# A change to a kernel

A Trainium2 kernel in raw Bass. Each change is traced through the code before it is run; then its result is given, and at the end why.

## The inputs

From the reference program:

~~~python
D_MODEL = 1024
BATCH = 1
SEQ = 256
DEPTH = 2
CHUNK = 64
LOOKBACK_CHUNKS = 8
BAND = (LOOKBACK_CHUNKS + 1) * CHUNK
N_MIXERS = 2
N_HEADS = 16
HEAD_DIM = D_MODEL // N_HEADS
MAX_REL = 128
N_REL = 2 * MAX_REL + 1
SSM_GROUP = 16
SSM_GROUPS = D_MODEL // SSM_GROUP
SSM_STATE = 64
DT_MIN = 1e-3
DT_MAX = 1e-1
N_EXPERT_GROUPS = 4
EXPERTS_PER_GROUP = 8
N_EXPERTS = N_EXPERT_GROUPS * EXPERTS_PER_GROUP
TOP_K = 2
D_EXPERT = D_MODEL // 4
RMS_EPS = 1e-6
NEG_BIG = -1e30
kernel_name = "interleaved_chunkattn_s5_hiermoe"
_drawn_inputs = setup_inputs
def setup_inputs(seed: int = 0) -> dict:
    key = jax.random.key(seed)
    ks = jax.random.split(key, 24)
    n_attn = (DEPTH + 1) // 2
    n_ssm = DEPTH // 2
    D, F = D_MODEL, D_EXPERT
    nrm = jax.random.normal
    f32 = jnp.float32
    log_step = jax.random.uniform(ks[5], (n_ssm, SSM_GROUPS), f32,
                                  float(np.log(DT_MIN)), float(np.log(DT_MAX)))
    lam_im_base = jnp.pi * jnp.arange(SSM_STATE, dtype=f32)
    return {
        "x": nrm(ks[0], (BATCH, SEQ, D), f32),
        "norm_mix": 1.0 + 0.02 * nrm(ks[1], (DEPTH, D), f32),
        "norm_ffn": 1.0 + 0.02 * nrm(ks[2], (DEPTH, D), f32),
        "norm_final": 1.0 + 0.02 * nrm(ks[3], (D,), f32),
        "attn_w_qkv": nrm(ks[4], (n_attn, D, 3 * D), f32) * D ** -0.5,
        "attn_w_o": nrm(ks[6], (n_attn, D, D), f32) * D ** -0.5,
        "attn_rel_bias": 0.1 * nrm(ks[7], (n_attn, N_HEADS, N_REL), f32),
        "ssm_lambda_re": -0.5 + 0.01 * nrm(ks[8], (n_ssm, SSM_GROUPS, SSM_STATE), f32),
        "ssm_lambda_im": lam_im_base + 0.01 * nrm(ks[9], (n_ssm, SSM_GROUPS, SSM_STATE), f32),
        "ssm_log_step": log_step,
        "ssm_b_re": nrm(ks[10], (n_ssm, SSM_GROUPS, SSM_STATE, SSM_GROUP), f32) * (2 * SSM_GROUP) ** -0.5,
        "ssm_b_im": nrm(ks[11], (n_ssm, SSM_GROUPS, SSM_STATE, SSM_GROUP), f32) * (2 * SSM_GROUP) ** -0.5,
        "ssm_c_re": nrm(ks[12], (n_ssm, SSM_GROUPS, SSM_GROUP, SSM_STATE), f32) * SSM_STATE ** -0.5,
        "ssm_c_im": nrm(ks[13], (n_ssm, SSM_GROUPS, SSM_GROUP, SSM_STATE), f32) * SSM_STATE ** -0.5,
        "ssm_d": nrm(ks[14], (n_ssm, D), f32),
        "ssm_w_out": nrm(ks[15], (n_ssm, D, 2 * D), f32) * D ** -0.5,
        "moe_w_group_router": nrm(ks[16], (DEPTH, D, N_EXPERT_GROUPS), f32) * D ** -0.5,
        "moe_b_group_router": 0.01 * nrm(ks[17], (DEPTH, N_EXPERT_GROUPS), f32),
        "moe_w_expert_router": nrm(ks[18], (DEPTH, N_EXPERT_GROUPS, D, EXPERTS_PER_GROUP), f32) * D ** -0.5,
        "moe_b_expert_router": 0.01 * nrm(ks[19], (DEPTH, N_EXPERT_GROUPS, EXPERTS_PER_GROUP), f32),
        "moe_w_gate": nrm(ks[20], (DEPTH, N_EXPERTS, D, F), f32) * D ** -0.5,
        "moe_w_up": nrm(ks[21], (DEPTH, N_EXPERTS, D, F), f32) * D ** -0.5,
        "moe_w_down": nrm(ks[22], (DEPTH, N_EXPERTS, F, D), f32) * F ** -0.5,
    }
def setup_inputs(seed=0):
    import zlib
    import numpy as np
    out = dict(_drawn_inputs(seed))
    spreads = {}
    factors = {}
    for name, (base, spread) in spreads.items():
        noise = np.random.default_rng([zlib.crc32(name.encode()), seed]).standard_normal(out[name].shape)
        drawn = base * np.exp(spread * noise) if base else spread * noise
        out[name] = __import__('jax').numpy.asarray(drawn.astype(out[name].dtype))
    for name, factor in factors.items():
        out[name] = (out[name] * factor).astype(out[name].dtype)
    return out
~~~

## The kernel

This version passes the check below. Parts that the changes do not touch are left out, as marked.

~~~python
from contextlib import ExitStack
import numpy as np
import concourse.bass as bass
from concourse import mybir
F32 = mybir.dt.float32
F32R = mybir.dt.float32r
I32 = mybir.dt.int32
ALU = mybir.AluOpType
ACT = mybir.ActivationFunctionType
AX = mybir.AxisListType
P = 128
D = 1024
T = 256
TT = T // P
KT = D // P
H, HD = 16, 64
HP = H // 2
CH = 64
MAXREL = 128
NREL = 2 * MAXREL + 1
G, GC, NS = 64, 16, 64
ST = G * NS // P
NCH = T // CH
EG, EPG = 4, 8
E = EG * EPG
F = D // 4
FT = F // P
CAP = 64
WINDOWS = T // CAP
QUAD = 4
QS = QUAD * CAP
NQ = E // QUAD
NR = EG + E
EPS = 1e-6
NEG = -1e30
RING = 4
SLOT = 3 * D * F // P
REV = 2 * T - 1 - P
WCOL = D // RING
HPS = WCOL // P
UNITS = 6
GU = 2 * D * F // P
WARM = {"start": 6, "norm": 7, "choice": 5, "ranks": 2, "state-space norm": 8, "last loads": 3}
TURNS = (2, 4)
def trunk_program(nc, a, out):
    ctx = ExitStack()
    with ctx:
        base = (nc.sbuf_base + 63) // 64 * 64
        where = [base]
        def fixed(name, shape, dt=F32):
            n = int(np.prod(shape[1:])) * 4
            t = nc.alloc_sbuf_tensor_at(name, shape, dt, offset=where[0])
            where[0] += (n + 63) // 64 * 64
            return t
        def sem(name):
            return ctx.enter_context(nc.semaphore(name))
# ... lines 57 to 68 left out
        before = fixed("before", [P, P])
# ... lines 70 to 86 left out
        def at(name, shape, off, dt=F32):
            return nc.alloc_sbuf_tensor_at(name, shape, dt, offset=arena + 4 * off)
        qk = at("qk", [P, 2, 4, T], 0)
        v = at("v", [P, 2, TT, WCOL], 2048)
        oT = at("oT", [P, KT, T], 3072)
# ... lines 92 to 126 left out
        def down_banks(r):
            return slice(2, 4) if r else slice(6, 8)
        def glu_bank(u):
            return (6, 7, 0, 1, 2, 3, 6, 7)[u]
        ps = ctx.enter_context(nc.psum_tensor("ps", [P, 8, 512], F32))
        rev_dram = nc.dram_tensor("rev_bias", (H, REV), F32).ap()
# ... lines 133 to 149 left out
        s_done, nmax_ready, exp_done, p_ready, pt_done, pt_evac_a = (
            sem(n) for n in ("s_done", "nmax_ready", "exp_done", "p_ready", "pt_done", "pt_evac_a"))
        o_done, o_evac = sem("o_done"), sem("o_evac")
        proj_done, proj_added = sem("proj_done"), sem("proj_added")
# ... lines 154 to 190 left out
        def full_before(layer):
            return 48 + 16 + layer * (NQ * 32 + 32)
# ... lines 193 to 195 left out
            def __init__(self, eng, s, start=0):
                self.eng, self.s, self.start, self.n = eng, s, start, 0
            def __call__(self, ins):
                self.n += 1
                ins.then_inc(self.s, 1)
                self.eng.wait_ge(self.s, self.start + self.n)
        @block.sync
        def _(sp):
# ... lines 204 to 207 left out
            def load_qkv(s):
                for i in range(3):
                    sp.dma_start(ring[:, s, :].rearrange("p (i k n) -> p i k n", i=3, k=KT)[:, i],
                                 wqkv[:, :, i * D + s * WCOL:i * D + (s + 1) * WCOL]).then_inc(slot_full[s], 16)
            load_qkv(0)
            sp.wait_ge(rev_stored, 16)
# ... lines 214 to 244 left out
            def gate_up(layer, e, s, full):
                for i, w in enumerate((wg, wu)):
                    src = w[:, bass.ds(E * layer + e, 1), :].rearrange("p o n -> p (o n)")
                    sp.dma_start(ring[:, s, i * n_mat:(i + 1) * n_mat], src).then_inc(full[s], 16)
            def down(layer, e, s, full):
                src = wd[:, bass.ds(E * layer + e, 1), :].rearrange("p o n -> p (o n)")
                sp.dma_start(ring[:, s, GU:SLOT], src).then_inc(full[s], 16)
            def experts(layer):
                S = main[layer]
# ... lines 254 to 265 left out
                R = more[layer]
# ... lines 267 to 276 left out
            for s in range(RING):
                sp.wait_ge(slot_free[s], 1)
                sp.dma_start(ring[:, s, 0:KT * WCOL].rearrange("p (k n) -> p k n", k=KT),
                             wo[:, :, s * WCOL:(s + 1) * WCOL]).then_inc(slot_full[s], 16)
                down(0, s, s, down_full)
            experts(0)
# ... lines 283 to 297 left out
        def _(pool):
            pc = Chain(pool, pool_chain)
            def load_normw(i):
                pool.wait_ge(xn_ready, 2 * i)
                pool.dma_start(normw[:], norms[i].rearrange("(o d) -> o d", o=1).to_broadcast([P, D]))\
                    .then_inc(normw_loaded, 16)
            G_ = nc.gpsimd
            def discretise():
# ... lines 306 to 309 left out
                def by_group(ap):
                    return ap.rearrange("s (g p) -> s g p", g=2)
# ... lines 312 to 317 left out
                MAGIC = float(1.5 * 2 ** 23)
# ... lines 319 to 327 left out
                PI = float(np.nextafter(np.float32(np.pi), np.float32(0)))
                pc(G_.tensor_scalar(d[:, 6, :], ang, -PI, PI, ALU.max, ALU.min))
                pc(G_.tensor_scalar(t2, d[:, 6, :], 0.0, -2.0, ALU.min, ALU.mult))
                pc(G_.tensor_tensor(t1, d[:, 6, :], t2, ALU.add))
                G_.tensor_scalar(d[:, 7, :], t1, -1.0, float(np.pi / 2), ALU.mult, ALU.add).then_inc(ang_ready, 1)
                pool.wait_ge(ang_sin, 1)
                pool.wait_ge(step_exp, 2)
# ... lines 335 to 340 left out
                pc(G_.tensor_tensor(t2, li, li, ALU.mult))
                G_.tensor_tensor(den, t1, t2, ALU.add).then_inc(den_ready, 1)
                pool.wait_ge(inv_ready, 1)
                pc(G_.tensor_tensor(t1, nre, lr, ALU.mult))
# ... lines 345 to 429 left out
            for o in range(KT):
                pool.wait_ge(z_ready, o + 1)
                def by_tile(ap):
                    return ap.rearrange("p (k j t) -> p j k t", k=NCH, t=CH)
# ... lines 434 to 448 left out
                pool.wait_ge(q4_ready, o + 1)
                nc.gpsimd.tensor_tensor(q1, q1, q4[:], ALU.add).then_inc(q_ready, 1)
            pool.wait_ge(bu_used, 2 * KT)
            pool.wait_ge(z_ready, KT)
# ... lines 453 to 455 left out
        def _(act):
# ... lines 457 to 461 left out
            def norm_root(i):
                act.wait_ge(ms_ready, i + 1)
                nc.scalar.activation(small[:, 2, :], small[:, 1, :], ACT.Sqrt).then_inc(rms_ready, 1)
            def turn_evac(i):
                for g in range(4):
                    act.wait_ge(tr_done, 4 * i + g + 1)
                    tt, half = divmod(g, 2)
                    nc.scalar.copy(xnT[:, 4 * half:4 * half + 4, tt * P:(tt + 1) * P],
                                   ps[:, g % 2, :].rearrange("p (k t) -> p k t", k=4))\
                      .then_inc(tr_evac, 1)
            norm_root(0)
            turn_evac(0)
            def evac_qkv(u):
                s, c = divmod(u, UNITS)
                act.wait_ge(qkv_done, u + 1)
                src = ps[:, u % 3, 0:WCOL]
                dst = qk[:, s % 2, c, :] if c < 4 else v[:, s % 2, c - 4, :]
                if c < HPS:
                    dst = dst.rearrange("p (t q) -> p t q", t=TT)
                    src = src.rearrange("p (t q) -> p t q", t=TT)[:, :, ::-1]
                nc.scalar.copy(dst, src).then_inc(qkv_evac, 1)
            def exps(hp):
                act.wait_ge(nmax_ready, hp + 1)
                for h in range(2):
                    for qt in range(2):
                        w = slice(0, P) if qt == 0 else slice(P, 3 * P)
                        sl = s_sb[:, hp % 2, h, w]
                        nc.scalar.activation(sl, sl, ACT.Exp, bias=stat[:, 0, hp % 2, h, qt:qt + 1],
                                             accum_out=stat[:, 1, hp % 2, h, qt:qt + 1]).then_inc(exp_done, 1)
            def evac_pT(hp):
                act.wait_ge(pt_done, hp + 1)
                nc.scalar.copy(pT[:], ps[:, 5:7, 0:3 * P]).then_inc(pt_evac_a, 1)
            def evac_o(hp):
                act.wait_ge(o_done, hp + 1)
                nc.scalar.copy(oT[:, hp, :].rearrange("p (t q) -> p t q", t=TT),
                               ps[:, 7, 0:T].rearrange("p (t q) -> p t q", t=TT)[:, :, ::-1]).then_inc(o_evac, 1)
# ... lines 498 to 517 left out
            def take_gathered(S, n, us):
                for u in us:
                    act.wait_ge(S.gath_done, 4 * n + u + 1)
                    nc.scalar.copy(xg[:, 2 * u:2 * u + 2, :], ps[:, u % 2, :].rearrange("p (c s) -> p c s", c=2))\
                      .then_inc(S.xg_evac, 1)
            def take_turned(S, n):
                act.wait_ge(S.turn_done, n + 1)
                nc.scalar.copy(pickT[:], ps[:, 5, :].rearrange("p (r t) -> p r t", r=2)).then_inc(S.pt_evac, 1)
# ... lines 526 to 544 left out
            def moe_start(S, n):
                take_gathered(S, n, range(4))
                take_turned(S, n)
            def layer_moe(layer):
                i = 2 * layer + 1
                norm_root(i)
                turn_evac(i)
                for tt in range(TT):
                    act.wait_ge(xn_ready, 2 * i + tt + 1)
                    nc.scalar.copy(xh[:, tt, :], xn[:, tt, :]).then_inc(xh_ready, 1)
                act.wait_ge(logit_done, layer + 1)
                nc.scalar.copy(logT[0:NR, :], ps[0:NR, 2, 0:T]).then_inc(logit_evac, 1)
                act.wait_ge(glog_ready, layer + 1)
                nc.scalar.activation(gexp[:], gexp[:], ACT.Exp).then_inc(gexp_done, 1)
                act.wait_ge(e2_ready, layer + 1)
                nc.scalar.activation(small[:, 9, :], small[:, 8, :], ACT.Exp).then_inc(e2_done, 1)
                moe_start(main[layer], 0)
                with act.Fori(0, NQ - 1) as it:
                    moe_act(main[layer], it, False)
                moe_act(main[layer], NQ - 1, True)
                act.wait_ge(count_ready, layer + 1)
                most = act.value_load(count_i[0:1, layer:layer + 1], min_val=0, max_val=T)
                with act.If(most > CAP):
                    with act.Fori(0, WINDOWS - 1) as w:
                        moe_start(more[layer], w * NQ)
                        with act.Fori(0, NQ - 1) as it:
                            moe_act(more[layer], w * NQ + it, False)
                        moe_act(more[layer], w * NQ + NQ - 1, True)
                act.nop()
# ... lines 574 to 576 left out
            def gelu(o):
                act.wait_ge(gelu_in, o + 1)
                nc.scalar.activation(yT[:, o, :], yb[:, o % 2, :], ACT.Gelu_apprx_tanh).then_inc(gelu_done, 1)
            def gate(u):
                act.wait_ge(glu_done, u + 1)
                if u >= 2:
                    act.wait_ge(glu_added, u - 1)
                nc.scalar.activation(sig[:, u % 2, :], ps[:, glu_bank(u), WCOL:2 * WCOL], ACT.Sigmoid).then_inc(sig_done, 1)
            for o in range(KT):
                gelu(o)
            for u in range(2 * RING):
                gate(u)
            layer_moe(1)
            norm_root(4)
        @block.vector
        def _(dve):
            lk = Chain(dve, dve_chain)
            V = nc.vector
            def norm(i):
                ss, ms, rt, r0, t0, t1, rs = (small[:, j, :] for j in (0, 1, 2, 3, 4, 5, 6))
                for tt in range(TT):
                    lk(V.tensor_tensor_reduce(out=xn[:, tt, :], in0=x[:, tt, :], in1=x[:, tt, :], scale=1.0, scalar=0.0,
                                              op0=ALU.mult, op1=ALU.add, accum_out=ss[:, tt:tt + 1]))
                V.tensor_scalar(ms, ss, 1.0 / D, EPS, ALU.mult, ALU.add).then_inc(ms_ready, 1)
                dve.wait_ge(rms_ready, i + 1)
                lk(V.reciprocal(r0, rt))
                lk(V.tensor_tensor(t0, r0, r0, ALU.mult))
                lk(V.tensor_tensor(t1, t0, ms, ALU.mult))
                lk(V.tensor_scalar(t0, t1, -0.5, 1.5, ALU.mult, ALU.add))
                lk(V.tensor_tensor(rs, r0, t0, ALU.mult))
                if i:
                    dve.wait_ge(normw_loaded, 16 * i)
                else:
                    dve.wait_ge(normw0_loaded, 16)
                for tt in range(TT):
# ... lines 612 to 617 left out
            dve.wait_ge(x_loaded, 16)
            norm(0)
            dve.wait_ge(bias_loaded, 32)
            for col in (P - CH, 3 * P - CH):
                lk(V.memset(bias[P - CH:P, :, col:col + CH], NEG))
            def att_norm(hp):
                b = hp % 2
                dve.wait_ge(exp_done, 4 * hp + 4)
                lk(V.reciprocal(stat[:, 2, b], stat[:, 1, b]))
                for qt, w in ((0, slice(0, P)), (1, slice(P, 3 * P))):
                    n = w.stop - w.start
                    V.tensor_tensor(s_sb[:, b, :, w], s_sb[:, b, :, w],
                                    stat[:, 2, b, :, qt:qt + 1].to_broadcast([P, 2, n]), ALU.mult).then_inc(p_ready, 1)
            def att_max(hp):
                b = hp % 2
                dve.wait_ge(s_done, hp + 1)
                if hp >= 2:
                    dve.wait_ge(pt_done, hp - 1)
                lk(V.scalar_tensor_tensor(out=s_sb[:, b], in0=ps[:, 3:5, 0:3 * P], scalar=HD ** -0.5,
                                          in1=bias[:, 2 * hp:2 * hp + 2, :], op0=ALU.mult, op1=ALU.add))
                lk(V.tensor_reduce(stat[:, 0, b, :, 0:1], s_sb[:, b, :, 0:P], AX.X, ALU.max, negate=True))
                V.tensor_reduce(stat[:, 0, b, :, 1:2], s_sb[:, b, :, P:3 * P], AX.X, ALU.max, negate=True)\
                 .then_inc(nmax_ready, 1)
            for hp in range(0, HP, HPS):
                att_max(hp)
                att_max(hp + 1)
                att_norm(hp)
                att_norm(hp + 1)
            for u in range(2 * RING):
                s, tt = divmod(u, 2)
                dve.wait_ge(proj_done, u + 1)
                xs = x[:, tt, s * WCOL:(s + 1) * WCOL]
                V.tensor_tensor(xs, xs, ps[:, u % 3, 0:WCOL], ALU.add).then_inc(proj_added, 1)
            dve.wait_ge(proj_added, 2 * RING)
            dve.wait_ge(den_ready, 1)
            V.reciprocal(disc[:, 0, :], disc[:, 5, :]).then_inc(inv_ready, 1)
            def routing(layer):
                def bc(ap, n):
                    return ap.unsqueeze(2).to_broadcast([P, TT, n])
                r0, r1, r2, r3, r4, r5 = (route[:, j] for j in range(6))
                v0, v1, v2, v3 = (small[:, j, :] for j in (7, 8, 9, 10))
                m1 = small[:, 11, :]
                gl, el = glog[:, :, 0:EG], glog[:, :, EG:]
                for tt in range(TT):
                    dve.wait_ge(xh_ready, 2 * layer + tt + 1)
                    V.tensor_tensor(xl[:, tt, :], xn[:, tt, :], xh[:, tt, :].bitcast(F32), ALU.subtract).then_inc(xl_ready, 1)
                dve.wait_ge(logits_turned, layer + 1)
                lk(V.tensor_tensor(glog[:], ps[:, 4, 0:TT * NR].rearrange("p (t n) -> p t n", t=TT),
                                   router_b[:, layer].unsqueeze(1).to_broadcast([P, TT, NR]), ALU.add))
                lk(V.tensor_reduce(v0.unsqueeze(2), gl, AX.X, ALU.max))
                V.tensor_tensor(gexp[:], gl, bc(v0, EG), ALU.subtract).then_inc(glog_ready, 1)
                lk(V.tensor_tensor(r2[:, :, 0:EG], gl, bc(v0, EG), ALU.is_equal))
                lk(V.tensor_tensor(r3[:, :, 0:EG], r2[:, :, 0:EG], rev_g[:].unsqueeze(1).to_broadcast([P, TT, EG]), ALU.mult))
                lk(V.tensor_reduce(v1.unsqueeze(2), r3[:, :, 0:EG], AX.X, ALU.max))
                lk(V.tensor_tensor(r2[:, :, 0:EG], rev_g[:].unsqueeze(1).to_broadcast([P, TT, EG]), bc(v1, EG), ALU.is_equal))
                lk(V.tensor_scalar(r3[:, :, 0:EG], r2[:, :, 0:EG], 3e38, NEG, ALU.mult, ALU.add))
                lk(V.tensor_tensor(r4.rearrange("p t (g e) -> p t g e", g=EG), el.rearrange("p t (g e) -> p t g e", g=EG),
                                   r3[:, :, 0:EG].unsqueeze(3).to_broadcast([P, TT, EG, EPG]), ALU.min))
                reve = rev_e[:].unsqueeze(1).to_broadcast([P, TT, E])
                def first_max(src, top, hot):
                    lk(V.tensor_reduce(top.unsqueeze(2), src, AX.X, ALU.max))
                    lk(V.tensor_tensor(r3, src, bc(top, E), ALU.is_equal))
                    lk(V.tensor_tensor(r1, r3, reve, ALU.mult))
                    lk(V.tensor_reduce(v0.unsqueeze(2), r1, AX.X, ALU.max))
                    lk(V.tensor_tensor(hot, reve, bc(v0, E), ALU.is_equal))
                first_max(r4, m1, r5)
                lk(V.scalar_tensor_tensor(out=r0, in0=r5, scalar=2.0 * NEG, in1=r4, op0=ALU.mult, op1=ALU.add))
                first_max(r0, v2, r2)
                V.tensor_tensor(v1, v2, m1, ALU.subtract).then_inc(e2_ready, 1)
                V.tensor_tensor(sel[:], r5, r2, ALU.add).then_inc(sel_ready, 1)
                dve.wait_ge(gexp_done, layer + 1)
                lk(V.tensor_reduce(v3.unsqueeze(2), gexp[:], AX.X, ALU.add))
                lk(V.reciprocal(v3, v3))
                dve.wait_ge(e2_done, layer + 1)
                lk(V.tensor_scalar(v0, v2, 1.0, None, ALU.add))
                lk(V.reciprocal(m1, v0))
                lk(V.tensor_tensor(v0, m1, v3, ALU.mult))
                lk(V.tensor_tensor(v1, v0, v2, ALU.mult))
                lk(V.tensor_tensor(r0, r5, bc(v0, E), ALU.mult))
                lk(V.tensor_tensor(r1, r2, bc(v1, E), ALU.mult))
                lk(V.tensor_tensor(gates[:], r0, r1, ALU.add))
                dve.wait_ge(rank_done, layer + 1)
                lk(V.scalar_tensor_tensor(out=r1, in0=ps[:, 3, 0:TT * E].rearrange("p (t e) -> p t e", t=TT), scalar=1.0,
                                          in1=sel[:], op0=ALU.add, op1=ALU.mult))
                lk(V.tensor_scalar(rank[:], r1, -1.0, None, ALU.add))
                lk(V.tensor_reduce(r0[:, 0, 0:1], ps[:, 3, TT * E:(TT + 1) * E], AX.X, ALU.max))
                V.tensor_copy(count_i[:, layer:layer + 1], r0[:, 0, 0:1]).then_inc(count_ready, 1)
                dve.wait_ge(count_ready, layer + 1)
            def make_pick(S, n, it):
                V.tensor_copy(gq[:], gates[:, :, bass.ds(QUAD * it, QUAD)]).then_inc(S.pick_ready, 1)
                for tt in range(TT):
                    rk = rank[:, tt, bass.ds(QUAD * it, QUAD)].unsqueeze(2).to_broadcast([P, QUAD, CAP])
                    V.tensor_tensor(pick[:, tt], slot_iota[:].unsqueeze(1).to_broadcast([P, QUAD, CAP]), rk,
                                    ALU.is_equal).then_inc(S.pick_ready, 1)
            def take_gslot(S, n):
                dve.wait_ge(S.turn_done, n + 1)
                for h in range(2):
                    part = slice(CAP * h, CAP * (h + 1))
                    V.tensor_copy(gslot[part, :], ps[part, 4, 256 + h:256 + h + 7:6]).then_inc(S.gslot_ready, 1)
            def moe_start(S, n, it, w=None):
                if w is None:
                    dve.sem_inc(S.x_added, 4)
                make_pick(S, n, it)
                take_gslot(S, n)
            def moe_dve(S, n, it, last):
# ... lines 723 to 737 left out
                for u in range(4):
                    tt, h = divmod(u, 2)
                    dve.wait_ge(S.comb_done, 4 * n + u + 1)
                    xs = x[:, tt, 512 * h:512 * (h + 1)]
                    V.tensor_tensor(xs, xs, ps[:, (0, 1, 6, 7)[u], :], ALU.add).then_inc(S.x_added, 1)
                dve.wait_ge(S.x_added, 4 * n + 8)
            def take_constants():
# ... lines 745 to 758 left out
            def layer_moe(layer):
                i = 2 * layer + 1
                norm(i)
                routing(layer)
                S = main[layer]
                moe_start(S, 0, 0)
                if layer == 0:
                    with dve.Fori(0, TURNS[0]) as it:
                        moe_dve(S, it, it, False)
                    take_constants()
                    with dve.Fori(TURNS[0], TURNS[1]) as it:
                        moe_dve(S, it, it, False)
                    dve.wait_ge(b_turned, 1)
                    V.tensor_copy(bT[:], ps[:, 0:4, :].rearrange("p (r h) (i q) -> p r (h i) q", r=2, q=P))\
                     .then_inc(bT_evac, 1)
                    with dve.Fori(TURNS[1], NQ - 1) as it:
                        moe_dve(S, it, it, False)
                else:
                    with dve.Fori(0, NQ - 1) as it:
                        moe_dve(S, it, it, False)
                moe_dve(S, NQ - 1, NQ - 1, True)
                most = dve.value_load(count_i[0:1, layer:layer + 1], min_val=0, max_val=T)
                with dve.If(most > CAP):
                    dve.sem_inc(more[layer].x_added, 4)
                    with dve.Fori(0, WINDOWS - 1) as w:
                        V.tensor_scalar(rank[:], rank[:], float(CAP), None, ALU.subtract)\
                         .then_inc(more[layer].window, 1)
                        dve.wait_ge(more[layer].window, w + 1)
                        moe_start(more[layer], w * NQ, 0, w)
                        with dve.Fori(0, NQ - 1) as it:
                            moe_dve(more[layer], w * NQ + it, it, False)
                        moe_dve(more[layer], w * NQ + NQ - 1, NQ - 1, True)
                dve.nop()
# ... lines 792 to 803 left out
            def by_tile(ap):
                return ap.rearrange("p (k j t) -> p j k t", k=NCH, t=CH)
            def fourth(o):
                if o:
                    dve.wait_ge(q_ready, 2 * o)
                si = sinT[:, 4 * o:4 * o + 4, :].unsqueeze(2).to_broadcast([P, 4, NCH, CH])
                early = slice(0, NCH // 2)
                V.tensor_tensor(by_tile(q4[:])[:, :, early], by_tile(zb[:, o % 2, 0, :])[:, :, early], si[:, :, early],
                                ALU.mult).then_inc(q4_ready, 1)
                dve.wait_ge(q4_ready, o + 1)
            def step(o):
                mine = slice(4 * o, 4 * o + 4)
                zr, zi = zb[:, o % 2, 0, :], zb[:, o % 2, 1, :]
                if o >= 2:
                    dve.wait_ge(q_ready, 2 * (o - 1))
                for h in range(2):
                    dve.wait_ge(bu_done, 2 * o + h + 1)
                    bre, bim = (ps[:, 2 * h:2 * h + 2, T * r:T * (r + 1)].rearrange("p j (k t) -> p j k t", t=CH)
                                for r in range(2))
                    two = slice(4 * o + 2 * h, 4 * o + 2 * h + 2)
                    co, si = (t[:, two, :].unsqueeze(2).to_broadcast([P, 2, NCH, CH]) for t in (cosT, sinT))
                    zrh, zih = (by_tile(part)[:, 2 * h:2 * h + 2] for part in (zr, zi))
                    ta, tc = (tmp[:, 2 * T * i:2 * T * (i + 1)].rearrange("p (j k t) -> p j k t", j=2, t=CH) for i in range(2))
                    V.tensor_tensor(zrh, bre, co, ALU.mult)
                    V.tensor_tensor(ta, bim, si, ALU.mult)
                    V.tensor_tensor(zih, bim, co, ALU.mult)
                    V.tensor_tensor(tc, bre, si, ALU.mult).then_inc(bu_used, 1)
                    dve.wait_ge(bu_used, 2 * o + h + 1)
                    V.tensor_tensor(zrh, zrh, ta, ALU.add)
                    lk(V.tensor_tensor(zih, zih, tc, ALU.subtract))
                if o:
                    fourth(o - 1)
                if o >= 2:
                    finish(o - 2)
                dq = decayT[:, mine, :].rearrange("p j t -> p (j t)")
                z = zb[:, o % 2].rearrange("p r (k j t) -> p r k j t", k=NCH, t=CH)
                n = 4 * CH
                for k in range(NCH):
                    for r, part in enumerate((zr, zi)):
                        part = part[:, n * k:n * (k + 1)]
                        ins = V.tensor_tensor_scan(part, dq, part, 0.0, ALU.mult, ALU.add)
                        ins.then_inc(z_ready if (k == NCH - 1 and r) else dve_chain, 1)
                        if not (k == NCH - 1 and r):
                            lk.n += 1
                    if k < NCH - 1:
                        dve.wait_ge(dve_chain, lk.n)
                        last, swapped, head = z[:, :, k, :, CH - 1], z[:, ::-1, k, :, CH - 1], z[:, :, k + 1, :, 0]
                        c1, c2 = sc[:, 10:12, 0:4], sc[:, 12:14, 0:4]
                        V.tensor_tensor(c1, last, wre[:, mine].unsqueeze(1).to_broadcast([P, 2, 4]), ALU.mult)
                        lk(V.tensor_tensor(c2, swapped, wsg[:, :, mine], ALU.mult))
                        lk(V.tensor_tensor(c1, c1, c2, ALU.add))
                        lk(V.tensor_tensor(head, head, c1, ALU.add))
            def finish(o):
                dve.wait_ge(y_done, o + 1)
                if o >= 2:
                    dve.wait_ge(gelu_done, o - 1)
                V.scalar_tensor_tensor(out=yb[:, o % 2, :], in0=xnT[:, o, :], scalar=dskip[:, o:o + 1],
                                       in1=ps[:, 4 + o % 2, 0:T], op0=ALU.mult, op1=ALU.add).then_inc(gelu_in, 1)
            def glu(u):
                s, tt = divmod(u, TT)
                dve.wait_ge(sig_done, u + 1)
                xs = x[:, tt, s * WCOL:(s + 1) * WCOL]
                lk(V.tensor_tensor(sig[:, u % 2, :], sig[:, u % 2, :], ps[:, glu_bank(u), 0:WCOL], ALU.mult))
                V.tensor_tensor(xs, xs, sig[:, u % 2, :], ALU.add).then_inc(glu_added, 1)
            for o in range(KT):
                step(o)
# ... lines 870 to 873 left out
            for u in range(2 * RING):
                glu(u)
            dve.wait_ge(glu_added, 2 * RING)
            layer_moe(1)
            norm(4)
        @block.tensor
        def _(pe):
            mm = nc.tensor.matmul
            def turn(i):
                for g in range(4):
                    tt, half = divmod(g, 2)
                    pe.wait_ge(xn_ready, 2 * i + tt + 1)
                    if g >= 2:
                        pe.wait_ge(tr_evac, 4 * i + g - 1)
                    for k in range(4):
                        kt = 4 * half + k
                        ins = nc.tensor.transpose(ps[:, g % 2, k * P:(k + 1) * P],
                                                  xn[:, tt, kt * P:(kt + 1) * P], ident[:])
                    ins.then_inc(tr_done, 1)
                pe.wait_ge(tr_evac, 4 * i + 4)
            def keep_warm(bank, n):
                for _ in range(n):
                    mm(ps[:, bank, :], ones[:], ident[:].unsqueeze(1).to_broadcast([P, 4, P]), start=True, stop=True)
            pe.wait_ge(const_ready, 7)
            keep_warm(7, WARM["start"])
            turn(0)
            def qkv(u):
# ... lines 901 to 905 left out
                w = ring[:, s, :].rearrange("p (i k n) -> p i k n", i=3, k=KT)
                for kt in range(KT):
                    if c < 4:
                        ins = mm(ps[:, u % 3, 0:T], w[:, c // HPS, kt, (c % HPS) * P:(c % HPS + 1) * P], xnT[:, kt, :],
                                 start=(kt == 0), stop=(kt == KT - 1))
                    else:
                        ins = mm(ps[:, u % 3, 0:WCOL], xnT[:, kt, (c - 4) * P:(c - 3) * P], w[:, 2, kt, :],
                                 start=(kt == 0), stop=(kt == KT - 1))
                ins.then_inc(qkv_done, 1)
                if c == UNITS - 1:
                    pe.wait_ge(qkv_done, u + 1)
                    pe.sem_inc(slot_free[s], 1)
            def scores(hp):
                if hp:
                    pe.wait_ge(nmax_ready, hp)
                pe.wait_ge(qkv_evac, UNITS * (hp // HPS) + 4)
                for h in range(2):
                    rows = slice(HD * h, HD * (h + 1))
                    par_s, pair = (hp // HPS) % 2, hp % HPS
                    q, kk = qk[rows, par_s, pair, :], qk[rows, par_s, HPS + pair, :]
                    mm(ps[:, 3 + h, 0:P], q[:, 0:P], kk[:, 0:P], start=True, stop=True)
                    ins = mm(ps[:, 3 + h, P:3 * P], q[:, P:T], kk[:, 0:T], start=True, stop=True)
                ins.then_inc(s_done, 1)
            def turn_p(hp):
                pe.wait_ge(p_ready, 2 * hp + 2)
                if hp:
                    pe.wait_ge(pt_evac_a, hp)
                for h in range(2):
                    for j in range(3):
                        ins = nc.tensor.transpose(ps[:, 5 + h, j * P:(j + 1) * P],
                                                  s_sb[:, hp % 2, h, j * P:(j + 1) * P], ident[:])
                ins.then_inc(pt_done, 1)
            def mix(hp):
                pe.wait_ge(qkv_evac, UNITS * (hp // HPS) + UNITS)
                pe.wait_ge(pt_evac_a, hp + 1)
                if hp:
                    pe.wait_ge(o_evac, hp)
                for h in range(2):
                    rows = slice(HD * h, HD * (h + 1))
                    vv = v[:, (hp // HPS) % 2]
                    cols = slice(HD * (2 * (hp % HPS) + h), HD * (2 * (hp % HPS) + h + 1))
                    mm(ps[rows, 7, 0:P], vv[:, 0, cols], pT[:, h, 0:P], start=True, stop=True)
                    mm(ps[rows, 7, P:T], vv[:, 0, cols], pT[:, h, P:2 * P], start=True, stop=False)
                    ins = mm(ps[rows, 7, P:T], vv[:, 1, cols], pT[:, h, 2 * P:3 * P], start=False, stop=True)
                ins.then_inc(o_done, 1)
            def project(u, kts):
                s, tt = divmod(u, TT)
                if kts[0] == 0:
                    pe.wait_ge(slot_full[s], 64)
                    if u < 3:
                        pe.wait_ge(qkv_evac, UNITS * RING)
                        pe.wait_ge(o_evac, 3)
                    else:
                        pe.wait_ge(proj_added, u - 2)
                elif kts[0] == 3:
                    pe.wait_ge(o_evac, 6)
                w = ring[:, s, 0:KT * WCOL].rearrange("p (k n) -> p k n", k=KT)
                for kt in kts:
                    ins = mm(ps[:, u % 3, 0:WCOL], oT[:, kt, tt * P:(tt + 1) * P], w[:, kt, :],
                             start=(kt == 0), stop=(kt == KT - 1))
                if kts[-1] == KT - 1:
                    ins.then_inc(proj_done, 1)
                    if tt == 1:
                        pe.wait_ge(proj_done, u + 1)
                        pe.sem_inc(slot_free[s], 1)
            for u in range(UNITS - 1):
                qkv(u)
            scores(0)
            qkv(UNITS - 1)
            for s in range(1, RING + 1):
                u, hp = UNITS * s, HPS * (s - 1)
                steps = [(qkv, u), (qkv, u + 1), (scores, hp + 1), (qkv, u + 2), (turn_p, hp),
                         (qkv, u + 3), (mix, hp), (qkv, u + 4), (turn_p, hp + 1), (scores, hp + 2),
                         (qkv, u + 5), (mix, hp + 1)]
                for step, arg in steps:
                    if step is qkv and s == RING:
                        part, unit_o = divmod(arg - u, 3)
                        project(unit_o, range(3 * part, 3 * part + 3))
                    elif step is not scores or arg < HP:
                        step(arg)
            pe.wait_ge(o_evac, HP)
            for u in range(2 * RING):
                project(u, range(6 if u < 3 else 0, KT))
            def router(layer):
                pe.wait_ge(small_loaded, 16 * 18)
                for kt in range(KT):
                    ins = mm(ps[0:NR, 2, 0:T], router_w[:, layer, kt, :], xnT[:, kt, :], start=(kt == 0), stop=(kt == KT - 1))
                ins.then_inc(logit_done, 1)
                pe.wait_ge(logit_evac, layer + 1)
                for tt in range(TT):
                    ins = nc.tensor.transpose(ps[:, 4, tt * NR:(tt + 1) * NR], logT[0:NR, tt * P:(tt + 1) * P],
                                              ident[0:NR, 0:NR])
                ins.then_inc(logits_turned, 1)
                keep_warm(5, WARM["choice"])
                pe.wait_ge(sel_ready, layer + 1)
                mm(ps[:, 3, 0:E], before[:], sel[:, 0, :], start=True, stop=True)
                mm(ps[:, 3, E:2 * E], before[:], sel[:, 1, :], start=True, stop=False)
                mm(ps[:, 3, E:2 * E], ones[:], sel[:, 0, :], start=False, stop=True)
                mm(ps[:, 3, 2 * E:3 * E], ones[:], sel[:, 0, :], start=True, stop=False)
                mm(ps[:, 3, 2 * E:3 * E], ones[:], sel[:, 1, :], start=False, stop=True).then_inc(rank_done, 1)
                keep_warm(5, WARM["ranks"])
            def gather(S, n, us):
                xs = [t[:].rearrange("p t (q c) -> p t q c", c=KT) for t in (xh, xl)]
                for u in us:
                    if u >= 2:
                        pe.wait_ge(S.xg_evac, 4 * n + u - 1)
                    for c in range(2):
                        for i in range(2 * TT):
                            part, tt = divmod(i, TT)
                            ins = mm(ps[:, u % 2, c * QS:(c + 1) * QS], xs[part][:, tt, :, 2 * u + c],
                                     pick[:, tt].rearrange("p e s -> p (e s)"), start=(i == 0), stop=(i == 2 * TT - 1))
                    ins.then_inc(S.gath_done, 1)
            def turn_pick(S, n):
                for r in range(2):
                    for tt in range(TT):
                        nc.tensor.transpose(ps[:, 5, (2 * r + tt) * P:(2 * r + tt + 1) * P],
                                            pick[:, tt, 2 * r:2 * r + 2].rearrange("p e s -> p (e s)").bitcast(F32), ident[:])
                for r in range(2):
                    for tt in range(TT):
                        ins = mm(ps[:, 4, 256 + QUAD * r:256 + QUAD * (r + 1)],
                                 pick[:, tt, 2 * r:2 * r + 2].rearrange("p e s -> p (e s)").bitcast(F32), gq[:, tt, :],
                                 start=(tt == 0), stop=(tt == TT - 1))
                ins.then_inc(S.turn_done, 1)
            def moe_start(S, n):
                pe.wait_ge(S.pick_ready, 3 * n + 3)
                pe.wait_ge(S.x_added, 4 * n + 4)
                gather(S, n, range(4))
                turn_pick(S, n)
            def moe_pe(S, n, start, dstart, per, dper, last):
                pe.wait_ge(S.xg_evac, 4 * n + 4)
                pe.wait_ge(S.gslot_ready, 2 * n + 2)
                for r in range(2):
                    for h in range(2):
                        pe.wait_ge(S.full[2 * r + h], start + per * (n + 1))
                    for c in range(KT):
                        for h in range(2):
                            s = 2 * r + h
                            w = ring[:, s, 0:GU].rearrange("p (u c f) -> p u c f", u=2, c=KT)[:, :, c, :]
                            ins = mm(ps[CAP * h:CAP * (h + 1), 2 + r, :], xg[:, c, CAP * s:CAP * (s + 1)], w,
                                     start=(c == 0), stop=(c == KT - 1))
                    ins.then_inc(S.gu_done, 1)
                    if last and r == 0:
                        keep_warm(4, WARM["last loads"])
                def turn_hidden(r):
                    pe.wait_ge(S.hid_ready, 2 * n + r + 1)
                    for j in range(FT):
                        ins = nc.tensor.transpose(ps[:, 4 + r, j * P:(j + 1) * P], hid[:, r, j:F:FT], ident[:])
                    ins.then_inc(S.hT_done, 1)
                def down_product(r):
                    pe.wait_ge(S.hT_evac, 2 * n + r + 1)
                    for h in range(2):
                        pe.wait_ge(S.dfull[2 * r + h], dstart + dper * (n + 1))
                    for j in range(FT):
                        for b in range(2):
                            for h in range(2):
                                s = 2 * r + h
                                w = ring[:, s, GU:SLOT].rearrange("p (j d) -> p j d", j=FT)[:, j, 512 * b:512 * (b + 1)]
                                ins = mm(ps[CAP * h:CAP * (h + 1), down_banks(r).start + b, :], hidT[:, r, j, CAP * h:CAP * (h + 1)], w,
                                         start=(j == 0), stop=(j == FT - 1))
                    ins.then_inc(S.down_done, 1)
                def combine(us, parts):
                    for u in us:
                        tt, b = divmod(u, 2)
                        for i in parts:
                            r, y = i // 2, (yh, yl)[i % 2]
                            ins = mm(ps[:, (0, 1, 6, 7)[u], :], pickT[:, r, tt * P:(tt + 1) * P],
                                     y[:, r, 512 * b:512 * (b + 1)], start=(i == 0), stop=(i == 3))
                        if parts[-1] == 3:
                            ins.then_inc(S.comb_done, 1)
# ... lines 1075 to 1093 left out
                pe.wait_ge(S.yl_done, 2 * n + 2)
                combine((0, 1), (3,))
                combine((2, 3), (0, 1, 2, 3))
            def banks_free(n):
                S = main[0]
                pe.wait_ge(S.x_added, 4 * n + 4)
                pe.wait_ge(S.xg_evac, 4 * n + 4)
            def turn_constants():
                banks_free(TURNS[0])
                pe.wait_ge(craw_loaded, 64)
                for r in range(2):
                    for i in range(KT):
                        ins = nc.tensor.transpose(ps[:, 2 * r + i // 4, (i % 4) * P:(i % 4 + 1) * P],
                                                  c_raw[:, r, i].rearrange("p u n -> p (u n)"), ident[:])
                ins.then_inc(c_turned, 1)
                pe.wait_ge(par_ready, 1)
                for j, src in enumerate((4, 1, 2, 9, 8)):
                    ins = nc.tensor.transpose(ps[:, 6, j * ST:(j + 1) * ST], disc[:, src, :], ident[0:ST, 0:ST])
                ins.then_inc(par_turned, 1)
                pe.wait_ge(par_evac, 1)
            def turn_inputs():
                banks_free(TURNS[1])
                pe.wait_ge(b_ready, 1)
                for r in range(2):
                    for i in range(KT):
                        ins = nc.tensor.transpose(ps[:, 2 * r + i // 4, (i % 4) * P:(i % 4 + 1) * P],
                                                  b_blk[:, r, 4 * i:4 * i + 4].rearrange("p s c -> p (s c)"), ident[:])
                ins.then_inc(b_turned, 1)
                pe.wait_ge(bT_evac, 1)
            def layer_moe(layer):
                keep_warm(5, WARM["norm"])
                turn(2 * layer + 1)
                router(layer)
                pe.wait_ge(xl_ready, 2 * layer + 2)
                def one_pass(n, last):
                    moe_pe(main[layer], n, full_before(layer), 16 * NQ * layer, 32, 16, last)
                moe_start(main[layer], 0)
                if layer == 0:
                    with pe.Fori(0, TURNS[0]) as it:
                        one_pass(it, False)
                    turn_constants()
                    with pe.Fori(TURNS[0], TURNS[1]) as it:
                        one_pass(it, False)
                    turn_inputs()
                    with pe.Fori(TURNS[1], NQ - 1) as it:
                        one_pass(it, False)
                else:
                    with pe.Fori(0, NQ - 1) as it:
                        one_pass(it, False)
                one_pass(NQ - 1, True)
                pe.wait_ge(count_ready, layer + 1)
                most = pe.value_load(count_i[0:1, layer:layer + 1], min_val=0, max_val=T)
                with pe.If(most > CAP):
                    pe.sem_inc(more[layer].ring_passed, 1)
                    def one_more(n, last):
                        moe_pe(more[layer], n, 0, 0, 192, 192, last)
                        pe.wait_ge(more[layer].down_done, 2 * n + 2)
                        pe.sem_inc(more[layer].ring_passed, 1)
                    with pe.Fori(0, WINDOWS - 1) as w:
                        moe_start(more[layer], w * NQ)
                        with pe.Fori(0, NQ - 1) as it:
                            one_more(w * NQ + it, False)
                        one_more(w * NQ + NQ - 1, True)
                pe.nop()
            layer_moe(0)
            keep_warm(5, WARM["state-space norm"])
            turn(2)
            def inputs(o, h):
                if o:
                    pe.wait_ge(bu_used, 2 * (o - 1) + h + 1)
                for r in range(2):
                    for j in range(2 * h, 2 * h + 2):
                        rows = slice(32 * j, 32 * (j + 1))
                        ins = mm(ps[:, j, T * r:T * (r + 1)], bT[rows, r, o, :], xnT[rows, o, :],
                                 start=True, stop=True, tile_position=(32 * j, 0))
                ins.then_inc(bu_done, 1)
            def outputs(o, r):
                pe.wait_ge(q_ready, 2 * o + r + 1)
                if r == 0 and o >= 2:
                    pe.wait_ge(gelu_in, o - 1)
                for j in range(4):
                    rows = slice(32 * j, 32 * (j + 1))
                    ins = mm(ps[rows, 4 + o % 2, 0:T], cT[:, r, 4 * o + j, :],
                             qb[:, r, :].rearrange("p (k j t) -> p k j t", k=NCH, t=CH)[:, :, j, :],
                             start=(r == 0), stop=(r == 1), tile_position=(0, 32 * j))
# ... lines 1179 to 1182 left out
            def unit(u, kts):
                s, tt = divmod(u, TT)
                if kts[0] == 0:
                    pe.wait_ge(slot_full[s], full_before(1))
                    if 2 <= u < 6:
                        pe.wait_ge(bu_used, 2 * KT)
                    elif u >= 6:
                        pe.wait_ge(glu_added, u - 5)
                pe.wait_ge(gelu_done, kts[-1] + 1)
# ... lines 1192 to 1224 left out
_INS = ["x", "norm_mix", "norm_ffn", "norm_final", "attn_w_qkv", "attn_w_o", "attn_rel_bias", "ssm_lambda_re",
# ... lines 1226 to 1228 left out
def kernel(**inputs):
# ... lines 1230 to 1233 left out
    for name in _INS:
        arr = np.ascontiguousarray(inputs[name])
        arrays[f"in_{name}"] = arr
        aps[name] = nc.dram_tensor(f"in_{name}", arr.shape, mybir.dt.from_np(arr.dtype), kind="ExternalInput").ap()
    out = nc.dram_tensor("out_0", (1, T, D), F32, kind="ExternalOutput").ap()
# ... lines 1239 to 1242 left out
~~~

## The check

Each version is built for the chip and then run in the instruction-level simulator with its race detector on. The run must end, and the outputs must be finite and agree with the reference within bounds. A version can fail by a data race, a semaphore race, a deadlock, NaN or inf, wrong values, a read of memory that it has not written, or a refusal by the build. The simulator fills memory that was never written with NaN and refuses most reads of bytes that still belong to an earlier tile.

## Change 1, to the kernel above

~~~diff
--- before.py
+++ after.py
@@ -647,7 +647,7 @@
                 s, tt = divmod(u, 2)
                 dve.wait_ge(proj_done, u + 1)
                 xs = x[:, tt, s * WCOL:(s + 1) * WCOL]
-                V.tensor_tensor(xs, xs, ps[:, u % 3, 0:WCOL], ALU.add).then_inc(proj_added, 1)
+                V.tensor_tensor(xs, xs, ps[:, u % 7, 0:WCOL], ALU.add).then_inc(proj_added, 1)
             dve.wait_ge(proj_added, 2 * RING)
             dve.wait_ge(den_ready, 1)
             V.reciprocal(disc[:, 0, :], disc[:, 5, :]).then_inc(inv_ready, 1)
@@ -955,13 +955,17 @@
                     if u < 3:
                         pe.wait_ge(qkv_evac, UNITS * RING)
                         pe.wait_ge(o_evac, 3)
+                    elif u < 5:
+                        pe.wait_ge(nmax_ready, HP)
+                    elif u < 7:
+                        pe.wait_ge(pt_evac_a, HP)
                     else:
-                        pe.wait_ge(proj_added, u - 2)
+                        pe.wait_ge(proj_added, 1)
                 elif kts[0] == 3:
                     pe.wait_ge(o_evac, 6)
                 w = ring[:, s, 0:KT * WCOL].rearrange("p (k n) -> p k n", k=KT)
                 for kt in kts:
-                    ins = mm(ps[:, u % 3, 0:WCOL], oT[:, kt, tt * P:(tt + 1) * P], w[:, kt, :],
+                    ins = mm(ps[:, u % 7, 0:WCOL], oT[:, kt, tt * P:(tt + 1) * P], w[:, kt, :],
                              start=(kt == 0), stop=(kt == KT - 1))
                 if kts[-1] == KT - 1:
                     ins.then_inc(proj_done, 1)
@@ -982,10 +986,12 @@
                         part, unit_o = divmod(arg - u, 3)
                         project(unit_o, range(3 * part, 3 * part + 3))
                     elif step is not scores or arg < HP:
+                        if s == RING and arg == HP - 1 and step in (turn_p, mix):
+                            project(3 if step is turn_p else 4, range(6))
                         step(arg)
             pe.wait_ge(o_evac, HP)
             for u in range(2 * RING):
-                project(u, range(6 if u < 3 else 0, KT))
+                project(u, range(6 if u < 5 else 0, KT))
             def router(layer):
                 pe.wait_ge(small_loaded, 16 * 18)
                 for kt in range(KT):
~~~

### Trace

**Step 1. The hunks.**
Hunk 1 (vector): the residual add reads `ps[:, u % 7, 0:WCOL]` in place of `u % 3`, so units 0..7 read banks 0,1,2,3,4,5,6,0.
Hunk 2 (tensor, `project`): new first-call waits are `nmax_ready >= HP` for u = 3,4, `pt_evac_a >= HP` for u = 5,6 and `proj_added >= 1` for u = 7. The product goes to bank `u % 7`.
Hunk 3 (tensor, last interleaved round): `project(3, range(6))` is issued before `turn_p(7)`, and `project(4, range(6))` before `mix(7)`. The closing loop finishes u < 5 with k-tiles 6,7 and runs u = 5,6,7 whole.

**Step 2. Do writer and reader name the same bank?**
The matmul writes `ps[:, u % 7, 0:WCOL]` and the add reads `ps[:, u % 7, 0:WCOL]` after `dve.wait_ge(proj_done, u + 1)`. For u = 0 both use bank 0, for u = 4 bank 4, for u = 7 bank 0 again. `proj_done` rises only in the closing loop, in the order u = 0..7, because only there is `kts[-1] == KT - 1`. The shape is 256 fp32 columns, 1 KiB, inside one 2 KiB bank. The indices agree.

**Step 3. The instruction order on the tensor queue in the last round.**
With s = 4, `u = 24` and `hp = 6`. The order is project(0, 0..2), project(1, 0..2), scores(7), project(2, 0..2), turn_p(6), project(0, 3..5), mix(6), project(1, 3..5), the new project(3, 0..5), turn_p(7), project(2, 3..5), the new project(4, 0..5), mix(7). `scores(8)` is skipped. The condition `arg == HP - 1 and step in (turn_p, mix)` therefore fires exactly twice.

**Step 4. Do the new early units read `oT` too soon?**
project(3, 0..5) has `kts[0] == 0`, so it misses the branch `elif kts[0] == 3: pe.wait_ge(o_evac, 6)`, yet it reads `oT` tiles 3..5. However project(0, 3..5) executed that very wait earlier on the same queue. `o_evac` at 6 covers hp = 0..5, so tiles 0..5 are written. Tiles 6 and 7 are read only after `pe.wait_ge(o_evac, HP)`. This is closed.

**Step 5. Can the new `nmax_ready >= 8` wait block for ever?**
`nmax_ready` reaches 8 in `att_max(7)`. That needs `s_done >= 8`, from scores(7), which is issued before project(3), and `pt_done >= 6`, from turn_p(5), issued in the previous round. The vector order is att_max(6), att_max(7), att_norm(6), att_norm(7), so no step before `att_max(7)` needs turn_p(7). `slot_full[1] >= 64` is 48 from the three qkv loads plus 16 from the `wo` load. The `wo` load waits for `slot_free[1] >= 1`, given after qkv(11). Slot 2 for unit 4 is freed after qkv(17). There is no cycle.

**Step 6. Are banks 3 and 4 free for units 3 and 4?**
Their last attention contents come from scores(7), read by `in0=ps[:, 3:5, 0:3 * P]` in `att_max(7)`. That instruction goes through `lk`, which waits for its completion before the later reduction increments `nmax_ready`. The wait for 8 therefore orders the read before the first projection write. Later users of banks 3 and 4 in `router` follow `xn_ready`, `logit_evac` and `sel_ready`, all of which come after the residual adds. This is closed.

**Step 7. Are banks 5 and 6 free when units 5 and 6 begin?**
They hold turned probabilities, read by `nc.scalar.copy(pT[:], ps[:, 5:7, 0:3 * P]).then_inc(pt_evac_a, 1)`. A count of 8 covers hp = 7, the last reader. Both units start in the closing loop, after turn_p(7) and mix(7). The entry side is safe.

**Step 8. Is bank 0 free for unit 7?**
It holds unit 0's sum, and the first `proj_added` increment is completion of that unit's add. `pe.wait_ge(proj_added, 1)` covers it. Open partial sums of units 0..4 each have a bank of their own, so no `start` clears another unit's bits.

**Step 9. Who touches banks 5 and 6 next, after the projections?**
After the closing loop the tensor queue reaches `layer_moe(0)`. The text between holds only function definitions. Its first line is `keep_warm(5, WARM["norm"])`, seven matmuls of `mm(ps[:, bank, :], ones[:], ident..., start=True, stop=True)` over all 512 columns of bank 5. `keep_warm` contains no wait. In the former layout units used banks 0..2, so bank 5 then held only probabilities already evacuated. Now bank 5 holds unit 5's sum, which the vector engine reads in `V.tensor_tensor(xs, xs, ps[:, 5, 0:WCOL], ALU.add)`, making `proj_added` 6.

The question is whether anything makes the tensor engine observe `proj_added >= 6` before the warm matmuls. The waits it passes after issuing unit 5 are as follows. Unit 5 has tt = 1, so `pe.wait_ge(proj_done, 6)`, which is the tensor engine's own increment. Unit 6 waits `slot_full[3] >= 64` and `pt_evac_a >= 8`. Unit 7 waits `slot_full[3] >= 64`, `proj_added >= 1` and `proj_done >= 8`. The strongest statement about the adds is that the first is complete.

Could a load wait carry it indirectly? `slot_full[3] >= 64` comes from the `wo` load, which depends on `slot_free[3] >= 1`, given by qkv(23). That is long before the adds. Before the change, unit 7 waited `proj_added >= 5`, and no unit's data lay in bank 5. So no path orders the read of unit 5 before the warm matmuls.

**Step 10. Is it a conflict in the chip's sense?**
A TensorE write and a VectorE read of the same bank and quadrants with no semaphore between them is the case for which the Trainium skill's page "PSUM — Partial Sum Buffer" says the hardware does not arbitrate and that the bank must be guarded by semaphores. Here even the bytes overlap: columns 0..255 are read while columns 0..511 are overwritten with `start=True`. If the add of unit 5 ran late, x would receive the warm product instead of the projection. If it ran early, as is likely since units 6 and 7 add sixteen matmuls in between, the values would still be right. The missing order remains on either timing, and a race detector judges order.

**Step 11. The remaining places.**
Bank 6 of unit 6: the next tensor use is in the MoE, whose start waits `S.x_added`, raised by the vector engine after all adds. Banks 0 and 1: `turn(1)` waits `xn_ready`, which follows `dve.wait_ge(proj_added, 2 * RING)`. Both are closed, so bank 5 is the only exposed one. Parts of `moe_pe` and `qkv` are left out, but neither stands between the projection loop and the warm matmuls.

**Step 12. Weighing.**
Deadlock, operand legality and the early reads of `oT` all closed. The one fault is the unordered pair in bank 5: the residual add of unit 5 against `keep_warm(5, WARM["norm"])`. It exists on every schedule as a missing order, while wrong values would need unfavourable timing. The forecast is a data race on PSUM bank 5.

Verdict before the run: it fails with a data race (chance of passing: 4 in 100).

### Result

The version failed with a data race.

~~~text
PsumBankConflict: PSUM bank conflict (core 0): PE WRITE(ps) and the earlier DVE READ(ps) both use PSUM bank 5, partitions 0-31, and nothing orders them: the earlier instruction is DVE instruction #70 and engine PE is only synchronized with DVE instructions through #65.
Prior Instruction I-1633 : DVE TensorTensor wait:S[proj_done]>=6 out=[dt.float32@x_50_set+1536:[[2048, 128], [1, 256]]] in=[dt.float32@x_50_set+1536:[[2048, 128], [1, 256]], dt.float32@ps_set+2560:[[4096, 128], [1, 256]]] op=AluOpType.add  update:S[proj_added]++1
Current Instruction I-3531 :  PE Matmult out=[dt.float32@ps_set+2560:[[4096, 128], [1, 512]]] in=[dt.float32@ident_59_set:[[128, 128], [0, 4], [1, 128]], dt.float32@ones_61_set:[[128, 128], [1, 128]]] start_tensor_calc=True stop_tensor_calc=True tile_size=(128, 128) tile_position=(0, 0) 
~~~

## Trying a fix

Step 9 of the trace found this fault. DVE instruction #70 is unit 5's residual add (`proj_done` >= 6), which reads bank 5. The PE Matmult is `keep_warm(5, WARM["norm"])`. The PE is synchronized only through #65, unit 0's add, by `pe.wait_ge(proj_added, 1)`. A repair must make it wait for six adds.

~~~diff
--- before.py
+++ after.py
@@ -993,4 +993,5 @@
             for u in range(2 * RING):
                 project(u, range(6 if u < 5 else 0, KT))
+            pe.wait_ge(proj_added, 6)
             def router(layer):
                 pe.wait_ge(small_loaded, 16 * 18)
~~~

The wait stands after all eight units, and the sixth `proj_added` increment is the completion of unit 5's add, so the bank 5 read precedes the warm matmuls. It cannot deadlock: the vector engine needs only `proj_done` up to 6, already issued. The increments come from one queue in order. Banks 0 to 4 and 6 are next used after waits that follow all adds. The remaining risk is a fault in left-out lines that this one hid. Chance of passing: 93 in 100.

The patched version passed the check.

The run confirms the cure in the simulator; the patched version was not run on a chip. Six adds are the smallest count that covers bank 5. "A repair must make it wait for six adds" is too strong: warming bank 7 in layer 0 would do too, since `pe.wait_ge(o_evac, HP)` covers its last reader. The patch gives up the warm matmuls' possible overlap with the adds of units 1 to 5; `pe.wait_ge(proj_added, 1)` already put unit 0's add before them. The printed code shows no second place.

## Why change 1 failed

The rule, from the skill page on PSUM and from the message: a TensorE write and a VectorE access of one bank and quadrant need an order.

Before the change the units used banks 0 to 2, and bank 5's last reader was covered by mix(7)'s wait on `pt_evac_a`.

A chip is exposed too: the page says the hardware neither arbitrates nor stalls, raises an error and spoils colliding reads.

The trace in hindsight. The forecast was right, and step 9 decided it.

The 7 warm matmuls, the 16 matmuls of units 6 and 7, and the former wait of `proj_added` >= 5 recount correctly.

The patched version keeps the seven-bank layout and the early units 3 and 4. Its pass supports, in the simulator and for the whole version only, the closures of steps 4 to 8 and 11 on `oT`, deadlock and banks 0, 1, 3, 4, 5 and 6. The remark in step 10 that early adds would leave the values right is not run. Steps 5, 6 and 11 rest in part on left-out lines, such as the head of `qkv` and the increment of `xn_ready` in `norm`. No second fault was named.

To carry over. When a change moves results into other PSUM banks, list every later access to each newly used bank, warm-up matmuls with discarded output included, and find what orders it after the earlier accesses of other engines to the same bank and quadrant.
